# A change to a kernel

A Trainium2 kernel in Tile for eight cores. Each change is traced through the code before it is run; then its result is given, and at the end why.

## The inputs

From the reference program:

~~~python
D_MODEL = 1024
BATCH = 1
SEQ = 256
DEPTH = 2
HEAD_DIM = 64
SWA_Q_HEADS = 8
SWA_KV_HEADS = 2
SWA_WINDOW = 128
SWA_BLOCK = 128
MOBA_HEADS = 8
MOBA_BLOCK = 256
MOBA_TOPK = 3
MOBA_Q_CHUNK = 128
GLA_HEADS = 4
GLA_DK = 64
GLA_DV = 128
GLA_GATE_RANK = 16
GLA_GATE_TEMP = 16.0
GLA_CHUNK = 64
N_BRANCH = 3
SWA_OUT_W = SWA_Q_HEADS * HEAD_DIM
MOBA_OUT_W = MOBA_HEADS * HEAD_DIM
GLA_OUT_W = GLA_HEADS * GLA_DV
D_FF = 2816
N_EXPERTS = 8
TOP_K = 2
D_FF_EXPERT = 1408
RMS_EPS = 1e-6
N_DENSE = (DEPTH + 1) // 2
N_MOE = DEPTH // 2
IN_WIDTHS = (SWA_Q_HEADS * HEAD_DIM, SWA_KV_HEADS * HEAD_DIM, SWA_KV_HEADS * HEAD_DIM,
             MOBA_HEADS * HEAD_DIM, MOBA_HEADS * HEAD_DIM, MOBA_HEADS * HEAD_DIM,
             GLA_HEADS * GLA_DK, GLA_HEADS * GLA_DK, GLA_HEADS * GLA_DV, GLA_HEADS * GLA_DV,
             GLA_GATE_RANK, N_BRANCH * D_MODEL)
IN_TOTAL = sum(IN_WIDTHS)
kernel_name = 'hybrid_swa_moba_gla_moe_block'
_drawn_inputs = setup_float32
def setup_float32(seed: int = 0) -> dict:
    key = jax.random.key(0)
    ks = jax.random.split(key, 20)
    f32 = jnp.float32
    def nrm(k, shape, scale):
        return jax.random.normal(k, shape, f32) * scale
    def gain(k, shape):
        return 1.0 + 0.02 * jax.random.normal(k, shape, f32)
    return {
        'x': nrm(ks[0], (BATCH, SEQ, D_MODEL), 1.0),
        'norm1_g': gain(ks[1], (DEPTH, D_MODEL)),
        'w_in': nrm(ks[2], (DEPTH, D_MODEL, IN_TOTAL), D_MODEL ** -0.5),
        'swa_sinks': nrm(ks[3], (DEPTH, SWA_Q_HEADS), 0.5),
        'gla_w_gate': nrm(ks[4], (DEPTH, GLA_GATE_RANK, GLA_HEADS * GLA_DK), GLA_GATE_RANK ** -0.5),
        'gla_b_gate': nrm(ks[5], (DEPTH, GLA_HEADS * GLA_DK), 0.1),
        'gla_norm_g': gain(ks[6], (DEPTH, GLA_OUT_W)),
        'w_branch_a': nrm(ks[7], (DEPTH, SWA_OUT_W, D_MODEL), SWA_OUT_W ** -0.5),
        'w_branch_b': nrm(ks[8], (DEPTH, MOBA_OUT_W, D_MODEL), MOBA_OUT_W ** -0.5),
        'w_branch_c': nrm(ks[9], (DEPTH, GLA_OUT_W, D_MODEL), GLA_OUT_W ** -0.5),
        'w_o': nrm(ks[10], (DEPTH, D_MODEL, D_MODEL), D_MODEL ** -0.5),
        'norm2_g': gain(ks[11], (DEPTH, D_MODEL)),
        'ffn_w_gate': nrm(ks[12], (N_DENSE, D_MODEL, D_FF), D_MODEL ** -0.5),
        'ffn_w_up': nrm(ks[13], (N_DENSE, D_MODEL, D_FF), D_MODEL ** -0.5),
        'ffn_w_down': nrm(ks[14], (N_DENSE, D_FF, D_MODEL), D_FF ** -0.5),
        'moe_router': nrm(ks[15], (N_MOE, D_MODEL, N_EXPERTS), D_MODEL ** -0.5),
        'moe_w_gate': nrm(ks[16], (N_MOE, N_EXPERTS, D_MODEL, D_FF_EXPERT), D_MODEL ** -0.5),
        'moe_w_up': nrm(ks[17], (N_MOE, N_EXPERTS, D_MODEL, D_FF_EXPERT), D_MODEL ** -0.5),
        'moe_w_down': nrm(ks[18], (N_MOE, N_EXPERTS, D_FF_EXPERT, D_MODEL), D_FF_EXPERT ** -0.5),
        'final_norm_g': gain(ks[19], (D_MODEL,)),
    }
def setup_float32(seed=0):
    import zlib
    import numpy as np
    out = dict(_drawn_inputs(seed))
    spreads = {}
    factors = {}
    for name, (base, spread) in spreads.items():
        noise = np.random.default_rng([zlib.crc32(name.encode()), seed]).standard_normal(out[name].shape)
        drawn = base * np.exp(spread * noise) if base else spread * noise
        out[name] = jnp.asarray(drawn.astype(out[name].dtype))
    for name, factor in factors.items():
        out[name] = (out[name] * factor).astype(out[name].dtype)
    return out
def setup_inputs():
    return {k: jnp.asarray(v).astype(jnp.bfloat16) for k, v in setup_float32(0).items()}
~~~

## The kernel

This version passes the check below. Parts that the changes do not touch are left out, as marked.

~~~python
from concourse import mybir
import concourse.bass as bass
BF = mybir.dt.bfloat16
HF = mybir.dt.float16
F32 = mybir.dt.float32
U32 = mybir.dt.uint32
AF = mybir.ActivationFunctionType
ALU = mybir.AluOpType
AX = mybir.AxisListType
GROUPS = [list(range(8))]
CORES = ("core_a", "core_b", "hbm")
NEG = -1.0e30
EPS = 1e-6
# ... lines 14 to 26 left out
def kernel(tc, ins, outs):
# ... lines 28 to 30 left out
    with contextlib.ExitStack() as es:
        cp = es.enter_context(tc.sbuf_pool(name="consts", bufs=1))
# ... lines 33 to 35 left out
        wps = es.enter_context(tc.psum_pool(name="warm", bufs=1)).tile([128, 512], F32, name="wps")
        K(tc, nc, ins, out, cp, wp, ap, pp, wps).run()
class Acts:
# ... lines 39 to 42 left out
    def st(self, b, k):
        return self.flat[:, k, b * 128:(b + 1) * 128]
class K:
    def __init__(self, tc, nc, ins, out, cp, wp, ap, pp, wps):
        self.wps = wps
        self.tc, self.nc, self.ins, self.out = tc, nc, ins, out
        self.cp, self.wp, self.ap, self.pp = cp, wp, ap, pp
    def ps(self, name, dt=F32):
        n = 512 if dt == F32 else 1024
        return self.pp.tile([128, n], dt, name=name, tag="ps")
    def at(self, shape, dt, name, bufs=1):
        return self.ap.tile(shape, dt, name=name, tag=name, bufs=bufs)
    def after(self, dma, inst):
        if inst is None:
            return dma
        self.tc.add_manual_dep(
            dma.ins, inst.ins.name,
            mybir.DependencyInfo(mybir.DependencyClass.Sync, mybir.DependencyReason.DATA),
            reason="pace weight loads",
        )
        return dma
    def warm(self, n, after):
# ... lines 65 to 86 stand in the diff
        g.memset(self.tri[:], 1.0)
        g.affine_select(out=self.tri[:], in_=self.tri[:], compare_op=ALU.is_ge, fill=0.0,
                        base=0, pattern=[[1, 128]], channel_multiplier=-1)
        g.memset(self.tri[0:64, 64:128], 0.0)
        self.su = cp.tile([128, 128], BF, name="su")
        g.memset(self.su[:], 1.0)
        g.affine_select(out=self.su[:], in_=self.su[:], compare_op=ALU.is_gt, fill=0.0,
                        base=0, pattern=[[-1, 128]], channel_multiplier=1)
        g.memset(self.su[64:128, 0:64], 0.0)
        self.ones = cp.tile([128, 128], BF, name="ones")
# ... lines 97 to 107 stand in the diff
                        base=0, pattern=[[1, 128]], channel_multiplier=-1)
        self.mask = cp.tile([128, 384], BF, name="mask")
        g.memset(self.mask[:], 0.0)
# ... lines 111 to 113 left out
        pv = nc.vector.partition_id()
        nc.vector.tensor_copy(out=self.mask[:, 128:256], in_=bank[:, bass.ds(pv // 4, 1), :])
        self.iota8 = cp.tile([128, 8], F32, name="iota8")
        for e in range(8):
# ... lines 118 to 125 stand in the diff
        self.nsink = cp.tile([128, 2, 2], F32, name="nsink")
# ... lines 127 to 157 stand in the diff
        s = pid // 4
        r2 = pid // 2
        kb0 = 512 + r2 * 64 + s * 256 + s * pid * 128 - s * r2 * 64
        ko1 = kb0 + s * 64
        vo0 = kb0 + 128 + s * 384
        vo1 = ko1 + 128 + s * 384
        odd = pid % 2
        wi = ins["w_in"]
        def ld(c, n, off):
            self.after(nc.sync.dma_start(
                out=w[:, :, c:c + n], in_=wi[l, :, off].rearrange("(k p) f -> p k f", p=128)), after)
# ... lines 169 to 177 stand in the diff
        ld(576, 64, bass.ds(vo1, 64))
        ld(640, 64, bass.ds(3328 + pid * 64, 64))
        return w
    def load_gates(self, l, after=None):
        nc, pid = self.nc, self.pid
        w = self.wp.tile([128, 8, 384], BF, name=f"wgt{l}", tag="wgt")
        for b in range(3):
            self.after(nc.sync.dma_start(
                out=w[:, :, b * 128:(b + 1) * 128],
                in_=self.ins["w_in"][l, :, bass.ds(3856 + b * 1024 + pid * 128, 128)].rearrange("(k p) f -> p k f", p=128)), after)
        return w
    def load_branch(self, l, after=None):
        nc, ins = self.nc, self.ins
        wab = self.wp.tile([128, 8, 128], BF, name=f"wab{l}", tag="wab")
        wc = self.wp.tile([64, 8, 128], BF, name=f"wc{l}", tag="wc")
        wo = self.wp.tile([128, 1024], BF, name=f"wo{l}", tag="wo")
        self.after(nc.sync.dma_start(out=wab[:, 0:4, :], in_=ins["w_branch_a"][l].rearrange("(k p) f -> p k f", p=128)), after)
        self.after(nc.sync.dma_start(out=wab[:, 4:8, :], in_=ins["w_branch_b"][l].rearrange("(k p) f -> p k f", p=128)), after)
        self.after(nc.sync.dma_start(out=wc[:], in_=ins["w_branch_c"][l].rearrange("(k p) f -> p k f", p=64)), after)
        self.after(nc.sync.dma_start(out=wo[:], in_=ins["w_o"][l]), after)
        return wab, wc, wo
    def load_ffn_gu(self, after=None):
        nc, ins = self.nc, self.ins
# ... lines 201 to 208 left out
    def load_ffn_d(self, after=None):
        nc, ins = self.nc, self.ins
        d = self.wp.tile([128, 3, 1024], BF, name="ffd")
        self.after(nc.sync.dma_start(out=d[:, 0:2, :], in_=ins["ffn_w_down"][0, 0:256].rearrange("(k p) f -> p k f", p=128)), after)
        self.after(nc.sync.dma_start(out=d[0:96, 2, :], in_=ins["ffn_w_down"][0, 256:352]), after)
        return d
    def load_moe_rows(self, t, w, ks, after=None):
        for k in ks:
            self.after(self.nc.sync.dma_start(
                out=t[:, k:k + 1, :], in_=self.ins[w][0, 0, k * 128:(k + 1) * 128].rearrange("(k p) f -> p k f", p=128)), after)
    def load_x(self):
        nc = self.nc
        xt = self.at([128, 2, 1024], BF, "xt")
        nc.sync.dma_start(out=xt[:, 0, :], in_=self.ins["x"][0, 0:128, :])
        nc.scalar.dma_start(out=xt[:, 1, :], in_=self.ins["x"][0, 128:256, :])
        self.xt = xt
    def first_norm(self):
        nc = self.nc
# ... lines 227 to 232 stand in the diff
        rstd = self.at([128, 2], F32, "rstd0")
        nc.scalar.activation(out=rstd[:], in_=ss[:], func=AF.Sqrt, scale=1.0 / 1024, bias=self.eps[:])
        nc.vector.reciprocal(out=rstd[:], in_=rstd[:])
        xn = self.ap.tile([128, 2, 1024], HF, name="xn", tag="parts", bufs=2)
        for b in range(2):
            nc.vector.tensor_scalar(out=xn[:, b, :], in0=xt[:, b, :], scalar1=rstd[:, b:b + 1], scalar2=None, op0=ALU.mult)
        hT = self.at([128, 8, 256], HF, "hflat", bufs=2)
        for q in range(4):
            pt = self.ps(f"xT{q}", HF)
            pv = pt[:, 0:512].rearrange("p (k t) -> p k t", k=2)
            for j in range(2):
                for b in range(2):
                    k = 2 * q + j
                    nc.tensor.transpose(pv[:, j, b * 128:(b + 1) * 128], xn[:, b, k * 128:(k + 1) * 128], self.idh[:])
            for j in range(2):
                k = 2 * q + j
                if q % 2 == 0:
                    nc.scalar.activation(out=hT[:, k, :], in_=pv[:, j, :], func=AF.Copy, scale=self.gains[:, k:k + 1])
# ... lines 251 to 260 stand in the diff
        xs = self.at([128, 8, 32], F32, "xs", bufs=2)
        nc.vector.tensor_copy(out=xs[:].rearrange("p k t -> p (k t)"), in_=pt[:, 0:256])
        return xs
    def featmm(self, out, w, c0, n, hT):
        last = None
        for k in range(8):
            last = self.nc.tensor.matmul(out, lhsT=w[:, k, c0:c0 + n], rhs=hT.mv(k), start=k == 0, stop=k == 7)
# ... lines 268 to 301 stand in the diff
        for b in range(2):
            T.matmul(pb[:, 256 + b * 64:320 + b * 64], lhsT=self.su[:], rhs=gl[:, b, 0:64], start=True, stop=True)
# ... lines 304 to 313 stand in the diff
            pss.append(s)
            hs = slice(64 * h, 64 * h + 64)
# ... lines 316 to 383 stand in the diff
            vs = slice(128 + 64 * h, 192 + 64 * h)
# ... lines 385 to 412 stand in the diff
        csrc = self.at([64, 256], HF, "csrc")
# ... lines 414 to 431 stand in the diff
            p = self.ps(f"pbr{b}")
            if b < 2:
                for k in range(4):
                    i = T.matmul(p[:, 0:256], lhsT=wab[:, 4 * b + k, :], rhs=oall[:, 4 * b + k, :], start=k == 0, stop=k == 3)
                    first = first or i
            else:
                for k in range(8):
                    T.matmul(p[:, 0:256], lhsT=wc[:, k, :], rhs=call[:, k, :], start=k == 0, stop=k == 7)
            zt = self.at([128, 256], F32, f"z{b}")
            V.scalar_tensor_tensor(out=zt[:], in0=tg[b][:], scalar=1.0, in1=p[:, 0:256], op0=ALU.add, op1=ALU.mult)
            z.append(zt)
            if b == 1:
                V.tensor_tensor(out=z[0][:], in0=z[0][:], in1=z[1][:], op=ALU.add)
        y = self.at([128, 256], HF, "y")
        V.tensor_tensor(out=y[:], in0=z[0][:], in1=z[2][:], op=ALU.add)
        parts = self.at([128, 8, 8, 32], HF, "parts", bufs=2)
        self.partials(parts, [(wo[:].unsqueeze(1), 0, 128, y[:])])
        return parts, first
    def partials(self, parts, terms, scale=0.5):
        nc = self.nc
        for j in range(4):
            p = self.ps(f"pp{j}")
            for h in range(2):
                kb = 2 * j + h
                for i, (w, f, n, a) in enumerate(terms):
                    last = nc.tensor.matmul(p[:, h * 256:(h + 1) * 256], lhsT=w[0:n, f, kb * 128:(kb + 1) * 128], rhs=a,
                                     start=i == 0, stop=i == len(terms) - 1)
# ... lines 459 to 470 stand in the diff
        self.exchange(recv[:], parts[:].rearrange("p s k t -> p s (k t)"), rearrange="R p S f -> S p R f")
        pr = self.ps("pr")
        for r in range(8):
            T.matmul(pr[:, 0:256], lhsT=self.idh[:], rhs=recv[:, r, :], start=r == 0, stop=r == 7)
        xn = self.at([128, 8, 32], F32, "xs", bufs=2)
        V.tensor_tensor(out=xn[:].rearrange("p k t -> p (k t)"), in0=xs[:].rearrange("p k t -> p (k t)"), in1=pr[:, 0:256], op=ALU.add)
        sq = self.at([128, 8, 32], BF, "sq")
        S.activation(out=sq[:], in_=xn[:], func=AF.Square)
        pq = self.ps("pq")
# ... lines 480 to 490 stand in the diff
        if last:
            return h
        hT = self.at([128, 8, 8, 32], HF, "hT", bufs=2)
        self.exchange(hT[:].rearrange("p r k t -> p r (k t)"), h[:].rearrange("p k t -> p (k t)"), repeat="R p f -> S p R f")
        flat = None
        if relayout:
# ... lines 497 to 503 stand in the diff
        acts = []
        first = None
        nt = len(widths)
        act = self.at([128, nt, 256], HF, f"act{nt}")
        for i, n in enumerate(widths):
            p = self.ps("pgu")
            f, _ = self.featmm(p[0:n, 0:256], g, i * 128, n, hT)
# ... lines 511 to 518 stand in the diff
            acts.append((i, n, act[0:n, i, :]))
        return acts, first
    def route(self, hT, wr):
        nc = self.nc
        V, S, T = nc.vector, nc.scalar, nc.tensor
        pl = self.ps("plog")
        for b in range(2):
            for k in range(8):
                T.matmul(pl[:, b * 8:b * 8 + 8], lhsT=hT.st(b, k), rhs=wr[:, k, :], start=k == 0, stop=k == 7)
        lg = self.at([128, 2, 8], F32, "lg")
        V.tensor_copy(out=lg[:].rearrange("p b e -> p (b e)"), in_=pl[:, 0:16])
# ... lines 530 to 535 left out
        V.tensor_copy(out=idf[:], in_=i8[:, :, 0:2])
        pr = self.at([128, 2, 2], F32, "prr")
        V.tensor_tensor(out=pr[:, :, 1], in0=m8[:, :, 1], in1=m8[:, :, 0], op=ALU.subtract)
        S.activation(out=pr[:, :, 1], in_=pr[:, :, 1], func=AF.Exp)
        V.tensor_scalar(out=pr[:, :, 0], in0=pr[:, :, 1], scalar1=1.0, scalar2=None, op0=ALU.add)
        V.reciprocal(out=pr[:, :, 0], in_=pr[:, :, 0])
        V.tensor_tensor(out=pr[:, :, 1], in0=pr[:, :, 1], in1=pr[:, :, 0], op=ALU.mult)
        V.scalar_tensor_tensor(out=pr[:], in0=idf[:], scalar=self.pidf[:], in1=pr[:], op0=ALU.is_equal, op1=ALU.mult)
        c = self.at([128, 2], F32, "comb")
        V.tensor_tensor(out=c[:], in0=pr[:, :, 0], in1=pr[:, :, 1], op=ALU.add)
        return c
    def run(self):
# ... lines 548 to 586 stand in the diff
        for b in range(2):
            nc.vector.tensor_scalar(out=dg[:, b, :], in0=self.ident[:], scalar1=c[:, b:b + 1], scalar2=None, op0=ALU.mult)
            nc.tensor.matmul(pc[:, b * 128:(b + 1) * 128], lhsT=self.ones[:], rhs=dg[:, b, :], start=True, stop=True)
        cb = self.at([128, 256], F32, "cb")
        nc.vector.tensor_copy(out=cb[:], in_=pc[:, 0:256])
        p0 = self.ps("pdummy")
        f1 = nc.tensor.matmul(p0[:, 0:8], lhsT=hT.st(0, 0), rhs=wr[:, 0, :], start=True, stop=True)
        self.load_moe_rows(mu, "moe_w_up", range(4, 8), f1)
# ... lines 595 to 601 stand in the diff
            nc.tensor.transpose(pf[0:32, k * 128:(k + 1) * 128], h[:, k, :], self.idh[:])
        fs = self.at([32, 1024], BF, "fs")
        nc.scalar.activation(out=fs[:, 0:512], in_=pf[0:32, 0:512], func=AF.Copy)
        nc.vector.tensor_copy(out=fs[:, 512:1024], in_=pf[0:32, 512:1024])
        fa = self.wp.tile([32, 8, 1024], BF, name="fa", tag="win")
        self.exchange(fa[:], fs[:], repeat="R p f -> S p R f")
        nc.sync.dma_start(out=self.out[0].rearrange("(r t) d -> t r d", t=32), in_=fa[:])
~~~

## The check

Each version is built for the chip and then run in the instruction-level simulator with its race detector on. The run must end, and the outputs must be finite and agree with the reference within bounds. A version can fail by a data race, a semaphore race, a deadlock, NaN or inf, wrong values, a read of memory that it has not written, or a refusal by the build. The simulator fills memory that was never written with NaN and refuses most reads of bytes that still belong to an earlier tile. Tile gives a tile its slot at its first write; tiles of one tag take their slots in the order in which the code first writes them, while other ready work may be reordered; a deadlock over slots is found when the kernel is built. The race detector takes semaphore waits and drains, with what follows from them, as order. Queue order serves between TensorE's matmuls and transposes, except in the row-tile case below; on another engine it does not order a compute instruction's write after an earlier compute instruction's read, whatever the distance. It also counts as data races, when nothing orders them, two engines on one PSUM bank and 32-partition quadrant, reads included; two matmuls from different row tiles of one tiling mode into one bank and quadrant; and two Pool instructions in which different Q7 cores both read or both write the same 16 partitions, the cores being counted from each operand's start partition. A wait on an engine's compute instruction covers its earlier compute instructions. Most reads of SBUF or PSUM bytes last written under another tensor's name are refused, padding included.

## Change 1, to the kernel above

~~~diff
--- before.py
+++ after.py
@@ -65,22 +65,28 @@
         with self.tc.issue_after(after.ins):
             for _ in range(n):
                 self.nc.tensor.matmul(self.wps[:], lhsT=self.wide[:, 0:128], rhs=self.wide[:], start=True, stop=True)
-    def preload_sqrt(self):
-        j = self.at([128, 1], F32, "sqj", bufs=2)
-        self.nc.scalar.activation(out=j[:], in_=self.eps[:], func=AF.Sqrt)
+    def preload(self, func, after):
+        with self.tc.issue_after(after.ins):
+            j = self.at([128, 1], F32, "sqj", bufs=2)
+            self.nc.scalar.activation(out=j[:], in_=self.eps[:], func=func)
     def exchange(self, dst, src, **kw):
         with self.tc.collective(replica_groups=GROUPS, shared_outs=[dst], sems=1) as cc:
             inc = cc.remote_dma_broadcast_einops(dst, src, remote_sem=cc.sems[0], **kw)
             cc.wait_inc(cc.sems[0], inc, acquire=[dst])
-    def consts(self):
+    def consts0(self):
         nc, cp = self.nc, self.cp
         g = nc.gpsimd
+        self.eps = cp.tile([128, 1], F32, name="eps")
+        nc.vector.memset(self.eps[:], EPS)
         self.ident = cp.tile([128, 128], BF, name="ident")
         g.memset(self.ident[:], 0.0)
         g.affine_select(out=self.ident[:], in_=self.ident[:], compare_op=ALU.not_equal, fill=1.0,
                         base=0, pattern=[[-1, 128]], channel_multiplier=1)
         self.idh = cp.tile([128, 128], HF, name="idh")
         g.tensor_copy(out=self.idh[:], in_=self.ident[:])
+    def consts(self):
+        nc, cp = self.nc, self.cp
+        g = nc.gpsimd
         self.wide = cp.tile([128, 512], BF, name="wide")
         g.memset(self.wide[:], 0.0)
         self.tri = cp.tile([128, 128], BF, name="tri")
@@ -97,11 +103,9 @@
         g.memset(self.ones[:], 1.0)
         self.mhalf = cp.tile([128, 2], F32, name="mhalf")
         g.memset(self.mhalf[:], -0.5)
-        self.eps = cp.tile([128, 1], F32, name="eps")
-        g.memset(self.eps[:], EPS)
         self.sgn = cp.tile([128, 1], F32, name="sgn")
-        g.memset(self.sgn[0:64, :], 1.0 / 16)
-        g.memset(self.sgn[64:128, :], -1.0 / 16)
+        g.memset(self.sgn[0:64, :], -1.0 / 16)
+        g.memset(self.sgn[64:128, :], 1.0 / 16)
         bank = cp.tile([128, 2, 128], BF, name="bank")
         g.memset(bank[:], 0.0)
         g.affine_select(out=bank[:, 0, :], in_=bank[:, 0, :], compare_op=ALU.is_gt, fill=NEG,
@@ -118,8 +122,7 @@
             g.memset(self.iota8[:, e:e + 1], float(e))
         self.pidf = cp.tile([128, 1], F32, name="pidf")
         nc.vector.tensor_copy(out=self.pidf[:], in_=self.iota8[:, bass.ds(pv, 1)])
-        sraw = cp.tile([128, 2, 8], BF, name="sraw")
-        nc.scalar.dma_start(out=sraw[:], in_=self.ins["swa_sinks"][:, :].partition_broadcast(128))
+        sraw = self.sraw
         sb = cp.tile([128, 2, 16], F32, name="sb")
         g.memset(sb[:], -NEG)
         nc.vector.tensor_scalar(out=sb[:, :, 0:8], in0=sraw[:], scalar1=-1.0, scalar2=None, op0=ALU.mult)
@@ -127,31 +130,42 @@
         nc.vector.tensor_copy(out=self.nsink[:], in_=sb[:, :, bass.ds(pv * 2, 2)])
     def small_loads(self):
         nc, cp, ins = self.nc, self.cp, self.ins
-        graw = cp.tile([40, 128], BF, name="graw")
-        nc.scalar.dma_start(out=graw[0:16, :], in_=ins["norm1_g"].rearrange("l (k p) -> (l k) p", p=128))
-        nc.scalar.dma_start(out=graw[16:32, :], in_=ins["norm2_g"].rearrange("l (k p) -> (l k) p", p=128))
-        nc.scalar.dma_start(out=graw[32:40, :], in_=ins["final_norm_g"].rearrange("(k p) -> k p", p=128))
-        self.graw = graw
+        self.g1 = cp.tile([16, 128], BF, name="g1")
+        nc.scalar.dma_start(out=self.g1[:], in_=ins["norm1_g"].rearrange("l (k p) -> (l k) p", p=128))
+        self.g2 = cp.tile([24, 128], BF, name="g2")
+        self.sraw = cp.tile([128, 2, 8], BF, name="sraw")
+    def small_loads2(self):
+        nc, ins = self.nc, self.ins
+        nc.sync.dma_start(out=self.sraw[:], in_=ins["swa_sinks"][:, :].partition_broadcast(128))
+        nc.sync.dma_start(out=self.g2[0:16, :], in_=ins["norm2_g"].rearrange("l (k p) -> (l k) p", p=128))
+        nc.sync.dma_start(out=self.g2[16:24, :], in_=ins["final_norm_g"].rearrange("(k p) -> k p", p=128))
     def gains_t(self):
         nc = self.nc
+        self.gains = self.cp.tile([128, 40], F32, name="gains")
         pg = self.ps("pgains", BF)
-        nc.tensor.transpose(pg[:, 0:40], self.graw[:], self.ident[0:40, 0:40])
-        self.gains = self.cp.tile([128, 40], F32, name="gains")
-        nc.vector.tensor_copy(out=self.gains[:], in_=pg[:, 0:40])
+        nc.tensor.transpose(pg[:, 0:16], self.g1[:], self.ident[0:16, 0:16])
+        nc.vector.tensor_copy(out=self.gains[:, 0:16], in_=pg[:, 0:16])
+    def gains_t2(self):
+        nc = self.nc
+        pg = self.ps("pgains2", BF)
+        nc.tensor.transpose(pg[:, 0:24], self.g2[:], self.ident[0:24, 0:24])
+        nc.vector.tensor_copy(out=self.gains[:, 16:40], in_=pg[:, 0:24])
+    def gla_loads(self):
+        nc, cp, ins, pid = self.nc, self.cp, self.ins, self.pid
+        head = pid // 2
+        self.wraw = cp.tile([17, 2, 64], BF, name="wraw")
+        nc.sync.dma_start(out=self.wraw[0:16, :, :], in_=ins["gla_w_gate"][:, :, bass.ds(head * 64, 64)].rearrange("l r d -> r l d"))
+        nc.sync.dma_start(out=self.wraw[16:17, :, :], in_=ins["gla_b_gate"][:, bass.ds(head * 64, 64)].unsqueeze(0))
+    def gla_loads2(self):
+        nc, cp, ins, pid = self.nc, self.cp, self.ins, self.pid
+        self.gnr = cp.tile([128, 2, 64], BF, name="gnr")
+        nc.sync.dma_start(out=self.gnr[:], in_=ins["gla_norm_g"][:, bass.ds(pid * 64, 64)].partition_broadcast(128))
     def gla_small(self):
-        nc, cp, ins = self.nc, self.cp, self.ins
-        pid = self.pid_act
-        head = pid // 2
-        wraw = cp.tile([17, 2, 64], BF, name="wraw")
-        nc.scalar.dma_start(out=wraw[0:16, :, :], in_=ins["gla_w_gate"][:, :, bass.ds(head * 64, 64)].rearrange("l r d -> r l d"))
-        nc.scalar.dma_start(out=wraw[16:17, :, :], in_=ins["gla_b_gate"][:, bass.ds(head * 64, 64)].unsqueeze(0))
+        nc, cp = self.nc, self.cp
         self.wgate = cp.tile([17, 2, 2, 64], BF, name="wgate")
-        nc.gpsimd.tensor_copy(out=self.wgate[:], in_=wraw[:].unsqueeze(2).to_broadcast([17, 2, 2, 64]))
-        gnr = cp.tile([128, 2, 64], BF, name="gnr")
-        src = ins["gla_norm_g"][:, bass.ds(pid * 64, 64)]
-        nc.scalar.dma_start(out=gnr[:], in_=src.partition_broadcast(128))
+        nc.gpsimd.tensor_copy(out=self.wgate[:], in_=self.wraw[:].unsqueeze(2).to_broadcast([17, 2, 2, 64]))
         self.gnh = cp.tile([128, 2, 64], F32, name="gnh")
-        nc.vector.tensor_scalar(out=self.gnh[:], in0=gnr[:], scalar1=0.5, scalar2=None, op0=ALU.mult)
+        nc.gpsimd.tensor_scalar(out=self.gnh[:], in0=self.gnr[:], scalar1=0.5, scalar2=None, op0=ALU.mult)
     def load_win(self, l, after=None):
         nc, ins, pid = self.nc, self.ins, self.pid
         w = self.wp.tile([128, 8, 720], BF, name=f"win{l}", tag="win")
@@ -169,9 +183,13 @@
         ld(704, 16, slice(3840, 3856))
         ld(256, 64, bass.ds(2304 + r2 * 64, 64))
         ld(320, 64, bass.ds(2560 + r2 * 64, 64))
+        if l == 0:
+            self.gla_loads()
         ld(0, 128, bass.ds(pid * 128 + s * 256, 128))
         ld(128, 64, bass.ds(kb0, 64))
         ld(192, 64, bass.ds(ko1, 64))
+        if l == 0:
+            self.gla_loads2()
         ld(384, 64, bass.ds(2816 + pid * 64, 64))
         ld(448, 64, bass.ds(2816 + pid * 64 + 64 - odd * 128, 64))
         ld(512, 64, bass.ds(vo0, 64))
@@ -227,6 +245,8 @@
         xt = self.xt
         junk = self.ap.tile([128, 2, 1024], BF, name="junk", tag="recv", bufs=2)
         ss = self.at([128, 2], F32, "ss0")
+        j = self.at([128, 1], F32, "sqj", bufs=2)
+        nc.scalar.activation(out=j[:], in_=self.eps[:], func=AF.Sqrt)
         nc.scalar.activation(out=junk[:, 0, :], in_=xt[:, 0, :], func=AF.Square, accum_out=ss[:, 0:1])
         nc.vector.scalar_tensor_tensor(out=junk[:, 1, :], in0=xt[:, 1, :], scalar=1.0, in1=xt[:, 1, :],
                                        op0=ALU.mult, op1=ALU.mult, accum_out=ss[:, 1:2])
@@ -251,10 +271,12 @@
                 else:
                     nc.vector.tensor_scalar(out=hT[:, k, :], in0=pv[:, j, :], scalar1=self.gains[:, k:k + 1], scalar2=None, op0=ALU.mult)
         return Acts(flat=hT)
-    def own_residual(self):
-        nc = self.nc
+    def load_own(self):
         xr = self.at([32, 1024], BF, "xr")
-        nc.sync.dma_start(out=xr[:], in_=self.ins["x"][0, bass.ds(self.pid * 32, 32), :])
+        self.nc.sync.dma_start(out=xr[:], in_=self.ins["x"][0, bass.ds(self.pid * 32, 32), :])
+        return xr
+    def own_residual(self, xr):
+        nc = self.nc
         pt = self.ps("xrT", BF)
         for k in range(8):
             nc.tensor.transpose(pt[:, k * 32:(k + 1) * 32], xr[:, k * 128:(k + 1) * 128], self.ident[0:32, 0:32])
@@ -268,34 +290,32 @@
             if k == 0:
                 first = last
         return first, last
-    def attention(self, l, hT, w):
+    def attention(self, l, hT, w, wgt):
+        with self.tc.manual_schedule(engines={mybir.EngineType.PE, mybir.EngineType.Activation, mybir.EngineType.DVE}):
+            return self.attention_body(l, hT, w, wgt)
+    def attention_body(self, l, hT, w, wgt):
         nc = self.nc
         V, S, T = nc.vector, nc.scalar, nc.tensor
-        pcg = self.ps("pcg")
+        pcg = self.ps("pcgz")
         first, _ = self.featmm(pcg[0:16, 0:256], w, 704, 16, hT)
         cgT = self.at([32, 256], HF, "cgT")
         nc.gpsimd.memset(cgT[:], 1.0)
         V.tensor_copy(out=cgT[0:16, :], in_=pcg[0:16, 0:256])
         pcqk = self.ps("pcqk")
         self.featmm(pcqk[:, 0:256], w, 256, 128, hT)
-        pz = self.ps("pz")
-        for b in range(2):
-            T.matmul(pz[:, b * 128:(b + 1) * 128], lhsT=cgT[0:17, b * 128:(b + 1) * 128],
+        for b in range(2):
+            T.matmul(pcg[:, 256 + b * 128:384 + b * 128], lhsT=cgT[0:17, b * 128:(b + 1) * 128],
                      rhs=self.wgate[:, l, :, :], start=True, stop=True)
-        az = self.at([128, 256], F32, "az")
-        S.activation(out=az[:], in_=pz[:, 0:256], func=AF.Abs)
-        S.activation(out=az[:], in_=az[:], func=AF.Exp, scale=-1.0)
-        S.activation(out=az[:], in_=az[:], func=AF.Ln, bias=1.0)
         gl = self.at([128, 2, 128], HF, "gl")
-        V.scalar_tensor_tensor(out=gl[:].rearrange("p b d -> p (b d)"), in0=pz[:, 0:256], scalar=0.0, in1=az[:],
-                               op0=ALU.min, op1=ALU.subtract)
-        pqk = self.ps("pqk")
+        S.activation(out=gl[:].rearrange("p b d -> p (b d)"), in_=pcg[:, 256:512], func=AF.Softplus, scale=-1.0)
+        pq = self.ps("pq_")
+        pk = self.ps("pk_")
         qT = self.at([128, 256], HF, "qT")
         kT = self.at([128, 256], HF, "kT")
-        self.featmm(pqk[:, 0:256], w, 0, 128, hT)
-        self.featmm(pqk[:, 256:512], w, 128, 128, hT)
-        S.activation(out=qT[:], in_=pqk[:, 0:256], func=AF.Copy, scale=0.125)
-        V.tensor_copy(out=kT[:], in_=pqk[:, 256:512])
+        self.featmm(pq[:, 0:256], w, 0, 128, hT)
+        S.activation(out=qT[:], in_=pq[:, 0:256], func=AF.Copy, scale=0.125)
+        self.featmm(pk[:, 0:256], w, 128, 128, hT)
+        V.tensor_copy(out=kT[:], in_=pk[:, 0:256])
         pb = self.ps("pb")
         for b in range(2):
             T.matmul(pb[:, b * 128:(b + 1) * 128], lhsT=gl[:, b, :], rhs=self.tri[:], start=True, stop=True)
@@ -304,10 +324,25 @@
         eb = self.at([128, 256], F32, "eb")
         S.activation(out=eb[:], in_=pb[:, 0:256], func=AF.Exp, scale=self.sgn[:])
         e3 = self.at([128, 2, 64], F32, "e3")
-        S.activation(out=e3[:].rearrange("p b d -> p (b d)"), in_=pb[:, 256:384], func=AF.Exp, scale=1.0 / 16)
+        S.activation(out=e3[:].rearrange("p b d -> p (b d)"), in_=pb[:, 256:384], func=AF.Exp, scale=-1.0 / 16)
+        ptm = []
+        def tokmm(b):
+            p = self.ps(f"ptm{b}")
+            ptm.append(p)
+            for k in range(8):
+                T.matmul(p[:, 0:384], lhsT=hT.st(b, k), rhs=w[:, k, 320:704], start=k == 0, stop=k == 7)
+        kdec = self.at([128, 2, 64], HF, "kdec")
+        vv = self.at([128, 2, 256], HF, "vv")
         P = self.at([128, 2, 384], HF, "P")
         nmax = self.at([128, 2, 2], F32, "nmax")
         den = self.at([128, 2, 2], F32, "den")
+        esk = self.at([128, 2, 2], F32, "esk")
+        qin = self.at([64, 256], F32, "qin")
+        kin = self.at([64, 256], F32, "kin")
+        tokmm(0)
+        V.scalar_tensor_tensor(out=qin[:], in0=pcqk[0:64, 0:256], scalar=0.125, in1=eb[0:64, :], op0=ALU.mult, op1=ALU.mult)
+        V.tensor_tensor(out=kin[:], in0=pcqk[64:128, 0:256], in1=eb[64:128, :], op=ALU.mult)
+        S.activation(out=vv[:, 0, :], in_=ptm[0][:, 64:320], func=AF.Copy)
         pss = []
         for h in range(2):
             s = self.ps(f"score{h}")
@@ -316,68 +351,66 @@
             T.matmul(s[:, 0:384], lhsT=self.ident[:], rhs=self.mask[:], start=True, stop=False, skip_group_check=True)
             T.matmul(s[:, 0:128], lhsT=qT[hs, 0:128], rhs=kT[hs, 0:128], start=False, stop=False, skip_group_check=True)
             T.matmul(s[:, 128:384], lhsT=qT[hs, 128:256], rhs=kT[hs, :], start=False, stop=True, skip_group_check=True)
-            V.tensor_reduce(out=nmax[:, h, 0:1], in_=s[:, 0:128], axis=AX.X, op=ALU.max, negate=True)
-            V.tensor_reduce(out=nmax[:, h, 1:2], in_=s[:, 128:384], axis=AX.X, op=ALU.max, negate=True)
-        ptm = []
-        for b in range(2):
-            p = self.ps(f"ptm{b}")
-            ptm.append(p)
-            for k in range(8):
-                T.matmul(p[:, 0:384], lhsT=hT.st(b, k), rhs=w[:, k, 320:704], start=k == 0, stop=k == 7)
-        nsk = self.nsink[:, l, :].unsqueeze(2).to_broadcast([128, 2, 2])
-        V.tensor_tensor(out=nmax[:], in0=nmax[:], in1=nsk, op=ALU.min)
-        esk = self.at([128, 2, 2], F32, "esk")
-        V.tensor_tensor(out=esk[:], in0=nmax[:], in1=nsk, op=ALU.subtract)
+        tokmm(1)
+        pa = self.ps("pa")
+        for b in range(2):
+            T.matmul(pa[:, b * 128:(b + 1) * 128], lhsT=kin[:, b * 128:(b + 1) * 128], rhs=qin[:, b * 128:(b + 1) * 128],
+                     start=True, stop=True)
         for h in range(2):
+            nsk = self.nsink[:, l, h:h + 1].to_broadcast([128, 2])
+            V.tensor_reduce(out=nmax[:, h, 0:1], in_=pss[h][:, 0:128], axis=AX.X, op=ALU.max, negate=True)
+            V.tensor_reduce(out=nmax[:, h, 1:2], in_=pss[h][:, 128:384], axis=AX.X, op=ALU.max, negate=True)
+            V.tensor_tensor(out=nmax[:, h, :], in0=nmax[:, h, :], in1=nsk, op=ALU.min)
+            V.tensor_tensor(out=esk[:, h, :], in0=nmax[:, h, :], in1=nsk, op=ALU.subtract)
             S.activation(out=P[:, h, 0:128], in_=pss[h][:, 0:128], func=AF.Exp, bias=nmax[:, h, 0:1], accum_out=den[:, h, 0:1])
             S.activation(out=P[:, h, 128:384], in_=pss[h][:, 128:384], func=AF.Exp, bias=nmax[:, h, 1:2], accum_out=den[:, h, 1:2])
-        S.activation(out=esk[:], in_=esk[:], func=AF.Exp)
-        V.tensor_tensor(out=den[:], in0=den[:], in1=esk[:], op=ALU.add)
-        V.reciprocal(out=den[:], in_=den[:])
-        for h in range(2):
-            V.tensor_scalar(out=P[:, h, 0:128], in0=P[:, h, 0:128], scalar1=den[:, h, 0:1], scalar2=None, op0=ALU.mult)
-            V.tensor_scalar(out=P[:, h, 128:384], in0=P[:, h, 128:384], scalar1=den[:, h, 1:2], scalar2=None, op0=ALU.mult)
-        qin = self.at([64, 256], F32, "qin")
-        kin = self.at([64, 256], F32, "kin")
-        V.scalar_tensor_tensor(out=qin[:], in0=pcqk[0:64, 0:256], scalar=0.125, in1=eb[0:64, :], op0=ALU.mult, op1=ALU.mult)
-        V.tensor_tensor(out=kin[:], in0=pcqk[64:128, 0:256], in1=eb[64:128, :], op=ALU.mult)
-        kdec = self.at([128, 2, 64], HF, "kdec")
-        vv = self.at([128, 2, 256], HF, "vv")
-        for b in range(2):
-            V.tensor_tensor(out=kdec[:, b, :], in0=ptm[b][:, 0:64], in1=e3[:, b, :], op=ALU.mult)
-            S.activation(out=vv[:, b, :], in_=ptm[b][:, 64:320], func=AF.Copy)
-        pa = self.ps("pa")
-        for b in range(2):
-            T.matmul(pa[:, b * 128:(b + 1) * 128], lhsT=kin[:, b * 128:(b + 1) * 128], rhs=qin[:, b * 128:(b + 1) * 128],
-                     start=True, stop=True)
+            S.activation(out=esk[:, h, :], in_=esk[:, h, :], func=AF.Exp)
+            if h == 0:
+                V.tensor_tensor(out=kdec[:, 0, :], in0=ptm[0][:, 0:64], in1=e3[:, 0, :], op=ALU.mult)
+        S.activation(out=vv[:, 1, :], in_=ptm[1][:, 64:320], func=AF.Copy)
+        V.tensor_tensor(out=kdec[:, 1, :], in0=ptm[1][:, 0:64], in1=e3[:, 1, :], op=ALU.mult)
         am = self.at([128, 2, 128], HF, "am")
         V.tensor_tensor(out=am[:], in0=pa[:, 0:256].rearrange("p (b t) -> p b t", b=2),
                         in1=self.tri[:].unsqueeze(1).to_broadcast([128, 2, 128]), op=ALU.mult)
-        pus = [self.ps("pu"), self.ps("pu1")]
-        pu = [pus[0][0:64, 0:128], pus[1][0:64, 0:128], pus[0][0:64, 128:256]]
+        pu = [pa[0:64, 256:384], pb[0:64, 384:512], pa[0:64, 384:512]]
         for n in range(3):
             rs_ = slice((n % 2) * 64, (n % 2) * 64 + 64)
             T.matmul(pu[n], lhsT=kdec[rs_, n // 2, :], rhs=vv[rs_, n // 2, 0:128], start=True, stop=True)
         st = self.at([64, 3, 128], F32, "st")
         S.activation(out=st[:, 0, :], in_=pu[0], func=AF.Copy)
-        for n in (1, 2):
-            V.scalar_tensor_tensor(out=st[:, n, :], in0=st[:, n - 1, :], scalar=eb[0:64, 64 * n + 63:64 * n + 64],
-                                   in1=pu[n], op0=ALU.mult, op1=ALU.add)
-        th = self.at([128, 2, 64], F32, "th")
-        rs = self.at([128, 2, 64], F32, "rs")
-        for b in range(2):
-            S.activation(out=th[:, b, :], in_=ptm[b][:, 320:384], func=AF.Tanh, scale=0.5)
-            V.scalar_tensor_tensor(out=rs[:, b, :], in0=th[:, b, :], scalar=1.0, in1=ptm[b][:, 320:384], op0=ALU.add, op1=ALU.mult)
-        nc.gpsimd.tensor_tensor(out=rs[:], in0=rs[:], in1=self.gnh[:, l, :].unsqueeze(1).to_broadcast([128, 2, 64]), op=ALU.mult)
+        po = self.ps("po")
         pT = self.ps("pT", HF)
+        PT = self.at([128, 2, 3, 128], HF, "PT")
+        PTf = PT[:].rearrange("p h j q -> p (h j q)")
         for h in range(2):
+            V.tensor_tensor(out=den[:, h, :], in0=den[:, h, :], in1=esk[:, h, :], op=ALU.add)
+            V.reciprocal(out=den[:, h, :], in_=den[:, h, :])
+            V.tensor_scalar(out=P[:, h, 0:128], in0=P[:, h, 0:128], scalar1=den[:, h, 0:1], scalar2=None, op0=ALU.mult)
+            V.tensor_scalar(out=P[:, h, 128:384], in0=P[:, h, 128:384], scalar1=den[:, h, 1:2], scalar2=None, op0=ALU.mult)
             for j in range(3):
                 c = (h * 3 + j) * 128
                 T.transpose(pT[:, c:c + 128], P[:, h, j * 128:(j + 1) * 128], self.idh[:])
-        PT = self.at([128, 2, 3, 128], HF, "PT")
-        PTf = PT[:].rearrange("p h j q -> p (h j q)")
-        V.tensor_copy(out=PTf[:, 0:384], in_=pT[:, 0:384])
-        S.activation(out=PTf[:, 384:768], in_=pT[:, 384:768], func=AF.Copy)
+            if h == 0:
+                for n in (1, 2):
+                    V.scalar_tensor_tensor(out=st[:, n, :], in0=st[:, n - 1, :], scalar=eb[0:64, 64 * n + 63:64 * n + 64],
+                                           in1=pu[n], op0=ALU.mult, op1=ALU.add)
+        for b in range(2):
+            T.matmul(po[:, b * 128:(b + 1) * 128], lhsT=am[:, b, :], rhs=vv[:, b, 0:128], start=True, stop=False, skip_group_check=True)
+            for n in (2 * b, 2 * b + 1):
+                if n:
+                    r0 = (n % 2) * 64
+                    T.matmul(po[r0:r0 + 64, b * 128:(b + 1) * 128], lhsT=qin[:, 64 * n:64 * n + 64], rhs=st[:, n - 1, :],
+                             start=False, stop=True, skip_group_check=True)
+        S.activation(out=PTf[:, 0:384], in_=pT[:, 0:384], func=AF.Copy)
+        V.tensor_copy(out=PTf[:, 384:768], in_=pT[:, 384:768])
+        th = self.at([128, 2, 64], F32, "th")
+        rs = self.at([128, 2, 64], F32, "rs")
+        gs = self.at([128, 2], F32, "gs")
+        gj = self.at([128, 2, 128], BF, "gj")
+        for b in range(2):
+            S.activation(out=gj[:, b, :], in_=po[:, b * 128:(b + 1) * 128], func=AF.Square, accum_out=gs[:, b:b + 1])
+        for b in range(2):
+            S.activation(out=th[:, b, :], in_=ptm[b][:, 320:384], func=AF.Tanh, scale=0.5)
         pab = self.ps("pab")
         for h in range(2):
             o = pab[64 * h:64 * h + 64, :]
@@ -385,28 +418,21 @@
             T.matmul(o[:, 0:128], lhsT=vv[:, 0, vs], rhs=PT[:, h, 0, :], start=True, stop=True, skip_group_check=True)
             T.matmul(o[:, 128:256], lhsT=vv[:, 0, vs], rhs=PT[:, h, 1, :], start=True, stop=False, skip_group_check=True)
             T.matmul(o[:, 128:256], lhsT=vv[:, 1, vs], rhs=PT[:, h, 2, :], start=False, stop=True, skip_group_check=True)
+        V.tensor_scalar(out=gs[:], in0=gs[:], scalar1=1.0 / 128, scalar2=EPS, op0=ALU.mult, op1=ALU.add)
+        nc.gpsimd.tensor_tensor(out=gs[:], in0=gs[:], in1=self.mhalf[:], op=ALU.pow)
         osrc = self.at([128, 256], HF, "osrc")
         V.tensor_copy(out=osrc[:], in_=pab[:, 0:256])
         oall = self.at([128, 8, 256], HF, "oall")
         self.exchange(oall[:], osrc[:], repeat="R p f -> S p R f")
-        po = self.ps("po")
-        for b in range(2):
-            T.matmul(po[:, b * 128:(b + 1) * 128], lhsT=am[:, b, :], rhs=vv[:, b, 0:128], start=True, stop=False, skip_group_check=True)
-            for n in (2 * b, 2 * b + 1):
-                if n:
-                    r0 = (n % 2) * 64
-                    T.matmul(po[r0:r0 + 64, b * 128:(b + 1) * 128], lhsT=qin[:, 64 * n:64 * n + 64], rhs=st[:, n - 1, :],
-                             start=False, stop=True, skip_group_check=True)
-        gs = self.at([128, 2], F32, "gs")
-        gj = self.at([128, 2, 128], BF, "gj")
-        for b in range(2):
-            S.activation(out=gj[:, b, :], in_=po[:, b * 128:(b + 1) * 128], func=AF.Square, accum_out=gs[:, b:b + 1])
-        V.tensor_scalar(out=gs[:], in0=gs[:], scalar1=1.0 / 128, scalar2=EPS, op0=ALU.mult, op1=ALU.add)
-        nc.gpsimd.tensor_tensor(out=gs[:], in0=gs[:], in1=self.mhalf[:], op=ALU.pow)
+        for b in range(2):
+            V.scalar_tensor_tensor(out=rs[:, b, :], in0=th[:, b, :], scalar=1.0, in1=ptm[b][:, 320:384], op0=ALU.add, op1=ALU.mult)
+            V.tensor_tensor(out=rs[:, b, :], in0=rs[:, b, :], in1=self.gnh[:, l, :], op=ALU.mult)
         oc = self.at([128, 2, 64], HF, "oc")
         for b in range(2):
             V.scalar_tensor_tensor(out=oc[:, b, :], in0=po[:, b * 128:b * 128 + 64], scalar=gs[:, b:b + 1], in1=rs[:, b, :],
                                    op0=ALU.mult, op1=ALU.mult)
+        pg = [self.ps("pg0")]
+        self.featmm(pg[0][:, 0:256], wgt, 0, 128, hT)
         pcT = self.ps("pcT", HF)
         for b in range(2):
             T.transpose(pcT[0:64, b * 128:(b + 1) * 128], oc[:, b, :], self.idh[:])
@@ -414,18 +440,19 @@
         S.activation(out=csrc[:], in_=pcT[0:64, 0:256], func=AF.Copy)
         call = self.at([64, 8, 256], HF, "call")
         self.exchange(call[:], csrc[:], repeat="R p f -> S p R f")
-        return oall, call, first
-    def mix(self, l, hT, wgt, wbr, oall, call):
+        tg = []
+        for b in range(3):
+            if b:
+                pg.append(self.ps(f"pg{b}"))
+                self.featmm(pg[b][:, 0:256], wgt, b * 128, 128, hT)
+            t = self.at([128, 256], F32, f"tg{b}")
+            S.activation(out=t[:], in_=pg[b][:, 0:256], func=AF.Tanh, scale=0.5)
+            tg.append(t)
+        return oall, call, tg, first
+    def mix(self, l, tg, wbr, oall, call):
         nc = self.nc
         V, S, T = nc.vector, nc.scalar, nc.tensor
         wab, wc, wo = wbr
-        tg = []
-        for b in range(3):
-            p = self.ps(f"pg{b}")
-            self.featmm(p[:, 0:256], wgt, b * 128, 128, hT)
-            t = self.at([128, 256], F32, f"tg{b}")
-            S.activation(out=t[:], in_=p[:, 0:256], func=AF.Tanh, scale=0.5)
-            tg.append(t)
         z = []
         first = None
         for b in range(3):
@@ -459,12 +486,12 @@
             o = parts[:, :, 2 * j:2 * j + 2, :].rearrange("p s k t -> p k s t")
             i_ = p[:].rearrange("p (k s t) -> p k s t", k=2, t=32)
             if j % 2 == 0:
-                nc.scalar.activation(out=o, in_=i_, func=AF.Copy, scale=scale)
+                ev = nc.scalar.activation(out=o, in_=i_, func=AF.Copy, scale=scale)
             else:
                 nc.vector.tensor_scalar(out=o, in0=i_, scalar1=scale, scalar2=None, op0=ALU.mult)
-        self.preload_sqrt()
-        self.warm(16, last)
-    def reduce_norm(self, parts, xs, gi, last=False, relayout=False):
+        self.preload(AF.Sqrt, ev)
+        self.warm(6, last)
+    def reduce_norm(self, parts, xs, gi, last=False, relayout=False, nxt=AF.Silu):
         nc = self.nc
         V, S, T = nc.vector, nc.scalar, nc.tensor
         recv = self.at([128, 8, 256], HF, "recv", bufs=2)
@@ -480,11 +507,13 @@
         for k in range(8):
             self.lastmm = T.matmul(pq[:, 0:32], lhsT=self.ones[:], rhs=sq[:, k, :], start=k == 0, stop=k == 7)
         if not last:
-            self.warm(20, self.lastmm)
+            self.warm(8, self.lastmm)
         xg = self.at([128, 8, 32], F32, "xg")
         V.tensor_tensor(out=xg[:], in0=xn[:], in1=self.gains[:, gi * 8:gi * 8 + 8].unsqueeze(2).to_broadcast([128, 8, 32]), op=ALU.mult)
         sd = self.at([128, 32], F32, "sd")
-        S.activation(out=sd[:], in_=pq[:, 0:32], func=AF.Sqrt, scale=1.0 / 1024, bias=self.eps[:])
+        sq_i = S.activation(out=sd[:], in_=pq[:, 0:32], func=AF.Sqrt, scale=1.0 / 1024, bias=self.eps[:])
+        if not last:
+            self.preload(nxt, sq_i)
         V.reciprocal(out=sd[:], in_=sd[:])
         h = self.at([128, 8, 32], HF, "hsh", bufs=2)
         V.tensor_tensor(out=h[:], in0=xg[:], in1=sd[:].unsqueeze(1).to_broadcast([128, 8, 32]), op=ALU.mult)
@@ -497,7 +526,7 @@
             flat = self.at([128, 8, 256], HF, "hflat", bufs=2)
             fv = flat[:].rearrange("p k (r t) -> p r k t", t=32)
             for half in range(2):
-                V.tensor_copy(out=fv[:, 4 * half:4 * half + 4], in_=hT[:, 4 * half:4 * half + 4])
+                self.lasth = V.tensor_copy(out=fv[:, 4 * half:4 * half + 4], in_=hT[:, 4 * half:4 * half + 4])
         return Acts(flat=flat, sh=hT), xn
     def glu(self, hT, g, u, widths, extra=None):
         nc = self.nc
@@ -511,8 +540,7 @@
             first = first or f
             self.featmm(p[0:n, 256:512], u, i * 128, n, hT)
             t = self.at([128, 256], F32, "glut", bufs=3)
-            nc.scalar.activation(out=t[0:n, :], in_=p[0:n, 0:256], func=AF.Tanh, scale=0.5)
-            nc.vector.scalar_tensor_tensor(out=t[0:n, :], in0=t[0:n, :], scalar=1.0, in1=p[0:n, 0:256], op0=ALU.add, op1=ALU.mult)
+            nc.scalar.activation(out=t[0:n, :], in_=p[0:n, 0:256], func=AF.Silu)
             if extra is not None:
                 nc.gpsimd.tensor_tensor(out=t[0:n, :], in0=t[0:n, :], in1=extra[0:n, :], op=ALU.mult)
             nc.vector.tensor_tensor(out=act[0:n, i, :], in0=t[0:n, :], in1=p[0:n, 256:512], op=ALU.mult)
@@ -548,39 +576,43 @@
         nc = self.nc
         self.load_x()
         self.pid = nc.sync.partition_id()
-        self.pid_act = nc.scalar.partition_id()
         self.small_loads()
+        self.consts0()
+        w0 = self.load_win(0)
+        with self.tc.high_priority():
+            self.gains_t()
+            hT = self.first_norm()
         self.consts()
-        w0 = self.load_win(0)
+        self.small_loads2()
         self.gla_small()
-        self.gains_t()
-        hT = self.first_norm()
         wgt0 = self.load_gates(0)
-        xs = self.own_residual()
         br0 = self.load_branch(0)
-        oall, call, _ = self.attention(0, hT, w0)
-        parts, m0 = self.mix(0, hT, wgt0, br0, oall, call)
+        xr = self.load_own()
+        oall, call, tg, _ = self.attention(0, hT, w0, wgt0)
+        xs = self.own_residual(xr)
+        self.gains_t2()
+        parts, m0 = self.mix(0, tg, br0, oall, call)
         gu = self.load_ffn_gu(m0)
         hT, xs = self.reduce_norm(parts, xs, 2)
         acts, f0 = self.glu(hT, gu[0], gu[1], [128, 128, 96])
         fd = self.load_ffn_d(f0)
         w1 = self.load_win(1, f0)
         parts = self.at([128, 8, 8, 32], HF, "parts", bufs=2)
-        self.partials(parts, [(fd, i, n, a) for i, n, a in acts])
-        hT, xs = self.reduce_norm(parts, xs, 1, relayout=True)
+        self.partials(parts, [(fd, i, n, a) for i, n, a in acts], scale=1.0)
+        hT, xs = self.reduce_norm(parts, xs, 1, relayout=True, nxt=AF.Softplus)
         mg = self.wp.tile([128, 8, 1408], BF, name="mg")
         mu = self.wp.tile([128, 8, 1408], BF, name="mu")
         md = self.wp.tile([128, 11, 1024], BF, name="md")
         wr = self.wp.tile([128, 8, 8], BF, name="wr")
-        oall, call, a1 = self.attention(1, hT, w1)
-        wgt1 = self.load_gates(1, a1)
+        wgt1 = self.load_gates(1, self.lasth)
+        oall, call, tg, a1 = self.attention(1, hT, w1, wgt1)
         br1 = self.load_branch(1, a1)
         with nc.allow_non_contiguous_dma("router columns"):
             self.after(nc.sync.dma_start(out=wr[:], in_=self.ins["moe_router"][0].rearrange("(k p) e -> p k e", p=128)), a1)
         self.load_moe_rows(mg, "moe_w_gate", range(8), a1)
-        parts, m1 = self.mix(1, hT, wgt1, br1, oall, call)
+        parts, m1 = self.mix(1, tg, br1, oall, call)
         self.load_moe_rows(mu, "moe_w_up", range(4), m1)
-        hT, xs = self.reduce_norm(parts, xs, 3, relayout=True)
+        hT, xs = self.reduce_norm(parts, xs, 3, relayout=True, nxt=AF.Exp)
         c = self.route(hT, wr)
         dg = self.at([128, 2, 128], BF, "dg")
         pc = self.ps("pcb")
@@ -595,7 +627,7 @@
         self.load_moe_rows(md, "moe_w_down", range(11), f1)
         acts, _ = self.glu(hT, mg, mu, [128] * 11, extra=cb)
         parts = self.at([128, 8, 8, 32], HF, "parts", bufs=2)
-        self.partials(parts, [(md, i, n, a) for i, n, a in acts])
+        self.partials(parts, [(md, i, n, a) for i, n, a in acts], scale=1.0)
         h = self.reduce_norm(parts, xs, 4, last=True)
         pf = self.ps("pf", HF)
         for k in range(8):
~~~

### Trace

1. The hunks in order.
- `preload` replaces `preload_sqrt`. `consts0` takes `eps`, `ident` and `idh`; `eps` moves to a Vector memset.
- `sgn` flips. `sraw` becomes `self.sraw` and its DMA leaves `consts`.
- `graw` [40,128] splits into `g1` [16,128] and `g2` [24,128]. `small_loads2`, `gains_t2`, `gla_loads` and `gla_loads2` are new, and `gnh` moves to Pool.
- `load_win` issues the GLA loads when l is 0. `first_norm` gains a Sqrt preload, and `load_own` splits off.
- `attention` runs under a manual schedule. `pz` joins `pcg`'s bank, `pqk` splits into two tiles, and Softplus replaces three ACTIVATEs.
- `pu` moves into spare columns of `pa` and `pb`. The gate matmuls move out of `mix`.
- `partials` and `reduce_norm` preload tables and warm less. `glu` uses Silu, with `scale=1.0` in the two FFN partials. `run` is reordered.

2. `eps` and the identities. `consts0()` stands before `gains_t()` and `first_norm()`. The first reads are `self.eps[:]` in the Sqrt preload, `self.ident[0:16, 0:16]`, and `self.idh` in the transposes. All three tiles are written earlier in the code. The `eps` memset is ordered with its readers by Tile's generated semaphores.

3. Who writes `sraw` before `consts` reads it? Before the change, `nc.scalar.dma_start(out=sraw[:], ...)` stood directly above the read. Now `small_loads` holds only `self.sraw = cp.tile([128, 2, 8], BF, name="sraw")`, which is an allocation with no write. The single writer is `nc.sync.dma_start(out=self.sraw[:], ...)` in `small_loads2`.
The new order in `run` is `small_loads()`, `consts0()`, `load_win(0)`, `gains_t()`, `first_norm()`, `consts()`, `small_loads2()`. Inside `consts` stands `nc.vector.tensor_scalar(out=sb[:, :, 0:8], in0=sraw[:], scalar1=-1.0, ...)`. It is traced ahead of the DMA.
Dependencies follow trace order, so this read has no producer. The later DMA becomes a write after that read and is made to wait for it, not the reverse. No printed line closes this.

4. How far does the unwritten value reach? 128 partitions x 16 bf16 elements of `sraw` go into `sb`. From there `self.nsink` is copied by `sb[:, :, bass.ds(pv * 2, 2)]`, and it enters `nmax` through `op=ALU.min` and `esk` through the subtract. Both layers are affected, on the four cores with `pv` 0 to 3, whose two columns of `sb` lie in 0:8; all eight cores execute the read. The tile takes its slot at its first write, so at the read it does not even have one. The first event is the read itself, before any attention arithmetic.

5. The other split loads. `g1` is written in `small_loads` and read in `gains_t`. `first_norm` reads gains columns 0 to 7, inside the 0:16 just written. `g2` is written in `small_loads2`, which precedes `gains_t2`; that fills 16:40. `reduce_norm(parts, xs, 2)` reads 16:24 afterwards. Rows 0..15 hold norm2 and 16..23 the final norm, matching gi 2, 3 and 4. `gi=1` uses 8:16 from `g1`.

6. The GLA loads. `wraw` and `gnr` are written inside `load_win(0)`, ahead of `gla_small()`. Partitions 0:16 plus 16:17 cover all 17. `self.pid` is set before `load_win`. The scaling of `gnr` on Pool is SBUF to SBUF, so the Pool ban on PSUM is not touched.

7. Arithmetic. Softplus(-z) equals max(-z,0) + ln(1+exp(-|z|)), the negative of the old `gl`. The flipped `sgn` and the -1/16 in `e3` restore the exponents. The old glu gave (1+tanh(x/2))·x = 2·silu(x) with scale 0.5, so Silu with scale 1.0 matches in both FFN calls. `mix` keeps the default 0.5 for its tanh gates.

8. `pcg` sharing a bank. The gate-rank group in 0:256 is finished and copied into `cgT` before the matmuls to 256:512, because those take `cgT` as `lhsT`. Their `start=True` clears has_written bits over the bank, not data, and nothing accumulates there later. Tile serialises the Vector read and the TensorE write of the bank.

9. `pu` sharing banks. `pu[0]` is pa 256:384, `pu[1]` is pb 384:512, and `pu[2]` is pa 384:512. `pb` used 0:384 and `pa` used 0:256, so columns are disjoint, and every group is a single matmul. Row tiles: n=0 and n=2 contract partitions 0:64, and n=1 contracts 64:128 into the other bank. `pa`'s own matmuls contract `kin`'s 0:64. No two different row tiles of that mode write one bank.

10. Slots of tag `ps` in the manual order. The pool size is in a left-out line. At `pa`, live tiles are `pb`, `ptm0`, two scores, `ptm1` and `pa`, six in all. The scores end at the Exp calls before `pT`. At `po` the live ones are `pb`, `pa`, `ptm0`, `ptm1`, `pT` and `po`, six again. At `pab`, `pb` and `pa` are finished with after the `st` steps, leaving five. Only one bank is taken by `wps`, so up to seven could fit; the count gives no cycle on its face.

11. `po` for b=0 opens with `start=True` over 128 rows, then n=1 adds rows 64:128 from `st[:, 0, :]`. For b=1, n=2 and n=3 use `st` 1 and 2, written in the h==0 branch before. The second `start=True` clears bits only after b=0's group is over, so the sum survives. In `pab` the two heads lie in different quadrants.

12. The remaining edges: `self.lasth` is set by the relayout call before `load_gates(1, self.lasth)`, and `ev` is set at j=0 and j=2 before `preload`. `xr` is loaded before `own_residual(xr)`. Each name has its writer.

13. The one fault is the Vector read of `self.sraw` in `consts()`, ahead of its sole write in `small_loads2()`. It is certain on every schedule, since trace order fixes the dependency. It should be met as a read of memory never written. A refusal by the build over a tile without a slot, or NaN reported downstream, are weaker alternatives for how it is reported.

Verdict before the run: it reads memory that it has not written, or goes out of bounds (chance of passing: 3 in 100).

### Result

The version read memory that it had not written, or went out of bounds.

~~~text
concourse.bass_interp.WorkerFailure: Worker process crashed during simulation: 1 (exit code 1), 2 (exit code 1), 3 (exit code 1), 4 (exit code 1), 5 (exit code 1), 6 (exit code 1), 7 (exit code 1), 8 (exit code 1)
Worker 1 raised RuntimeError: Attempt to read data for sbuf tensor sraw_118 (id: 9) accessed memory that's uninitialized
(The other workers' errors are in this exception's `raised`, and on stderr.)
~~~

## Trying a fix

Step 3 found it: worker 1's tensor `sraw_118` is `self.sraw`, read by the `sb` scaling in `consts()` before `small_loads2()` holds its only write. The other split loads already precede their readers, so swapping these two calls in `run` suffices.

~~~diff
--- before.py
+++ after.py
@@ -583,6 +583,6 @@
             self.gains_t()
             hT = self.first_norm()
+        self.small_loads2()
         self.consts()
-        self.small_loads2()
         self.gla_small()
         wgt0 = self.load_gates(0)
~~~

The DMA into all 128 partitions and 16 elements of `self.sraw` now precedes its read in the trace, so the Vector instruction waits for it. `small_loads2` needs only `g2` and `sraw`, both allocated in `small_loads`, and nothing from `consts`. No tile is added. What remains is a second fault hidden by the early stop: a bank shared by `pu`, or the new activation functions. Steps 7 to 11 found none. Chance of passing: 83 in 100.

The patched version passed the check.

The run confirms that giving the `sraw` read its writer first is enough for the check, and that the banks shared by `pu` and the new activation functions named in the forecast hid no second fault there; the patched version was not run on a chip. The patch cures the fault. The DMA stays on the sync queue and no part of the change is given up.

## Why change 1 failed

The deciding rule is that a read waits only for writes issued before it in the code; it comes from Tile's tracking of accesses, and the message confirms it. Before the change, the DMA issued just above the read in `consts` supplied both data and wait.

A chip would be harmed too (not run): nothing orders the DMA first, so the Vector engine would carry whatever those bytes held into `self.nsink` and the softmax terms of both layers.

The trace in hindsight. Step 3 decided it: it found the removed DMA, the single remaining writer, and the call order that puts the read first. Step 4 says that at the read the tile "does not even have one", meaning a slot; the simulator got as far as the read of the tile, so the build did not stop there. This also settles step 13's doubt about how the fault is reported: the read itself is refused, with no build refusal and no NaN downstream. Step 2 is wrong on one detail that changes nothing: `ident` is read first in `consts0` itself, by the in-place `affine_select`. Step 10 counts too many tiles at two points. The last readers of `pb` and `pa`, the `am` product and the `st` steps, stand before the first write of `po`, so by code order four tiles are live there: `ptm0`, `ptm1`, `pT` and `po`. At `pab` there are again four, since the copies into `PTf` have already read `pT`. The largest count stays six, at `pa`. Step 10 also rested on a left-out line for the size of the PSUM pool; the patched version keeps that slot order and passes, so the doubt closes for the check. The run showed no second fault.

To carry over. When a load moves out of a setup function into one called separately, list every read of its tile and confirm that the call holding the write comes before each of them in the code; allocating the tile earlier supplies no data and no wait.
